# A change to a kernel

A Trainium2 kernel in raw Bass. Each change is traced through the code before it is run; then its result is given, and at the end why.

## The inputs

From the reference program:

~~~python
D_MODEL = 1024
BATCH = 1
SEQ = 256
DEPTH = 2
N_META = 16
ATT_BLOCK = 128
ATT_HEADS = 16
ATT_HEAD_DIM = 64
DN_HEADS = 8
DN_HEAD_DIM = 128
DN_CONV = 4
DN_CHUNK = 64
FFN_DIM = 2816
FFN_CONV = 3
N_ATTN_LAYERS = (DEPTH + 1) // 2
N_DN_LAYERS = DEPTH // 2
ATT_HD = ATT_HEADS * ATT_HEAD_DIM
DN_HD = DN_HEADS * DN_HEAD_DIM
ATT_IN = 4 * ATT_HD + ATT_HEADS
DN_IN = 4 * DN_HD + 2 * DN_HEADS
EPS = 1e-6
NEG = -1e30
N_A = DEPTH // 2
N_B = DEPTH - N_A
H_A = 16
NOPE_A = 64
ROPE_A = 32
V_A = 64
Q_LORA = 768
KV_LORA = 256
WIDTH_A = H_A * V_A
QBLOCK = 128
H_B = 16
HD_B = 64
WIDTH_B = H_B * HD_B
MOBA_BLOCK = 256
MOBA_TOPK = 3
QCHUNK = 8
THETA = 10000.0
LN_EPS = 1e-5
RMS_EPS = 1e-6
ALPHA = (2 * DEPTH) ** 0.25
BETA = (8 * DEPTH) ** (-0.25)
_drawn_inputs = setup_inputs
def setup_inputs(seed=0):
    out = dict(first_inputs(seed))
    for name, value in second_inputs(seed + 1).items():
        if name != "x":
            out[name + "_2"] = value
    return out
def setup_inputs(seed=0):
    import zlib
    import numpy as np
    out = dict(_drawn_inputs(seed))
    spreads = {}
    factors = {'mla_q_norm_2': 8.0, 'mla_kv_norm_2': 8.0}
    for name, (base, spread) in spreads.items():
        noise = np.random.default_rng([zlib.crc32(name.encode()), seed]).standard_normal(out[name].shape)
        drawn = base * np.exp(spread * noise) if base else spread * noise
        out[name] = __import__('jax').numpy.asarray(drawn.astype(out[name].dtype))
    for name, factor in factors.items():
        out[name] = (out[name] * factor).astype(out[name].dtype)
    return out
~~~

## The kernel

This version passes the check below. Parts that the changes do not touch are left out, as marked.

~~~python
from contextlib import ExitStack
import numpy as np
import concourse.bass as bass
from concourse import mybir
F32 = mybir.dt.float32
F32R = mybir.dt.float32r
ALU = mybir.AluOpType
ACT = mybir.ActivationFunctionType
AX = mybir.AxisListType.X
P = 128
D = 1024
KT = D // P
META = 16
SEQ = 256
T = META + SEQ
# ... lines 16 to 19 left out
DNH = 8
C = 96
NC = 3
TP = C * NC
PAD = TP - T
# ... lines 25 to 91 left out
    at, where = 0, {}
# ... lines 93 to 101 left out
    at, where = 0, {}
# ... lines 103 to 116 left out
class Steps:
    def __init__(self, eng, sem):
        self.eng, self.sem, self.base, self.n = eng, sem, 0, 0
    def __call__(self, ins):
        ins.then_inc(self.sem, 1)
# ... lines 122 to 126 left out
        before = self.base + self.n
# ... lines 128 to 132 left out
def wait(eng, sem, value):
    if not isinstance(value, int) or value > 0:
        eng.wait_ge(sem, value)
def build(nc, x, table, params, w, out):
    tcol, tw = table_columns()
    pcol, pw = param_columns()
    unit0, at = {}, 0
# ... lines 140 to 143 left out
    with ctx:
        def sb(name, shape, rows=P):
            return ctx.enter_context(nc.sbuf_tensor(name, [rows, *shape], F32))
        def sem(name):
            return ctx.enter_context(nc.semaphore(name))
        banks = ctx.enter_context(nc.psum_tensor("banks", [P, 8, 512], F32))
        bank = [banks[:, i, :] for i in range(8)]
        ARENA = 73600
        X_AT, O_AT = ARENA, ARENA + 2 * 4 * KT * T
        SLAB = O_AT + 2 * 4 * KT * T
        slab_at = (nc.sbuf_base + 63) // 64 * 64
        ctx.enter_context(nc.sbuf_tensor("slab", [P, SLAB // 4 + 16], F32))
# ... lines 156 to 171 left out
        put_x, put_o = Place(X_AT, O_AT), Place(O_AT, SLAB)
        x_hi, x_lo = put_x("x_hi", [KT, T], dtype=F32R), put_x("x_lo", [KT, T], dtype=F32R)
# ... lines 174 to 198 left out
        act_step, dve_step, pool_step = sem("act_step"), sem("dve_step"), sem("pool_step")
# ... lines 200 to 204 left out
        put = Place(0, ARENA)
# ... lines 206 to 211 left out
        v_f = put("v_f", [T])
        gate, o_tmp = put("gate", [T]), put("o_tmp", [T])
        s_m = put("s_m", [2, 432])
        p_e = put("p_e", [2, 432])
        mx, rs, ri = put("mx", [2, 3]), put("rs", [2, 3]), put("ri", [2, 3])
        pt = put("pt", [2, 384])
        pt0 = put("pt0", [2, T], META)
        sp_a, sp_b, sp_c = (put(n, [T], 64) for n in ("sp_a", "sp_b", "sp_c"))
        rest = put.at
        SC = META + META + P + T
        rows_a = put("rows_a", [2, SC], P, F32R)
        c_2 = put("c_2", [SC])
        put.at = rest
        lat_op = put("lat_hi", [KT, T], dtype=F32R), put("lat_lo", [KT, T], dtype=F32R)
        kr_raw, kr_cos, kr_sin = (put(n, [SEQ]) for n in ("kr_raw", "kr_cos", "kr_sin"))
        q_copied, k_copied = sem("q_copied"), sem("k_copied")
        q_side, k_side = sem("q_side"), sem("k_side")
        qk_root = sem("qk_root")
        q_ready, k_ready, v_ready, gate_ready, th_ready = (sem(n) for n in (
            "q_ready", "k_ready", "v_ready", "gate_ready", "th_ready"))
        vf_ready, vt_done = sem("vf_ready"), sem("vt_done")
        o_ready, lat_ready, lat_hi_ready, lat_t = sem("o_ready"), sem("lat_ready"), sem("lat_hi_ready"), sem("lat_t")
        s_done, s_taken, max_ready, exp_done, p_ready = (sem(n) for n in (
            "s_done", "s_taken", "max_ready", "exp_done", "p_ready"))
        pt_done, pt_taken, o_done, o_taken = (sem(n) for n in ("pt_done", "pt_taken", "o_done", "o_taken"))
        small_done, rows_ready, kr_seen, kr_rot, kr_ready = (sem(n) for n in (
            "small_done", "rows_ready", "kr_seen", "kr_rot", "kr_ready"))
        ln_scaled = sem("ln_scaled")
        z_known, ln_done = sem("z_known"), sem("ln_done")
        put = Place(0, ARENA)
        hid_op = put("hid_hi", [FT, T], dtype=F32R), put("hid_lo", [FT, T], dtype=F32R)
        g_y, u_y, g_e, hid = (put(n, [2, T]) for n in ("g_y", "u_y", "g_e", "hid"))
        prod_ready, hid_hi_ready = sem("prod_ready"), sem("hid_hi_ready")
        tap_ready, conv_done, gelu_done, hid_ready = (sem(n) for n in (
            "tap_ready", "conv_done", "gelu_done", "hid_ready"))
        put = Place(0, ARENA)
        rows_d = put("rows_d", [DNH, TP], dtype=F32R)
        put.at = 0
        d_in = put("d_in", [DNH, TP], C)
        d_tr = put("d_tr", [DNH, TP], C)
        put.at -= 4 * DNH * TP
# ... lines 253 to 259 stand in the diff
        vb_all = put("vb_all", [DNH, NC, P], C)
        later_r = put("later_r", [TP], C, F32R)
        ident_r, gc_neg_r = put("ident_r", [C], C, F32R), put("gc_neg_r", [C], P, F32R)
        bg_two = put("bg_two", [TP])
        bg = put("bg", [TP])
        bg_t = put("bg_t", [NC, 64], C)
        eg_t, nbz = put("eg_t", [NC, DNH], C), put("nbz", [NC, DNH], C)
        g_last = put("g_last", [DNH, NC])
        put_o.at = O_AT
        kd_all = put_o("kd_all", [DNH, NC, P], C)
        g_pad = put_o("g_pad", [TP], 64)
        inv_at = put_o.at
        sd_a, sd_b, sd_c = (put_o(n, [T], 64) for n in ("sd_a", "sd_b", "sd_c"))
        put_o.at = inv_at
# ... lines 274 to 281 stand in the diff
        neg_a = sb("neg_a", [1], 64)
        o_raw = kn_all
        dn = {n: sem("dn_" + n) for n in (
            "tap", "conv", "sq", "ssq", "root", "inv", "gate", "bq", "bk", "row", "diff", "kn", "qn", "vt", "vt_out",
            "kk", "qq", "kt", "kt_out", "dec", "erow", "at", "qk", "qd", "raw", "negexp", "fixed", "two", "rows", "bg", "bgt",
            "pair", "clear", "x", "x_out", "dd", "d", "t", "d_in", "ks", "r", "u", "u_out", "o", "o_out", "s_up", "s_new",
            "osq", "osum", "oroot", "ohi", "olo", "oinv", "onorm", "ospread", "zero", "pads", "bgt_out", "eg", "ot")}
        block = ctx.enter_context(nc.Block())
        out_names = [n for n, kind, _ in STREAM if kind in ("out", "down")]
        out_stage = {n: i for i, n in enumerate(out_names)}
        def chunk(name, u, q):
            return u * 4 + (4 * unit0[name] + q)
        def chunk_width(name, q):
            return CHUNKS[KIND[name]][q]
        def split_hi(act, name, u, q):
            n, wd = chunk(name, u, q), chunk_width(name, q)
            act.wait_ge(loaded[q], u * 16 + 16 * (unit0[name] + 1))
            if unit0[name] or not isinstance(u, int) or u:
                act.wait_ge(chunk_used, n - 3)
            nc.scalar.activation(w_hi[:, q, 0:wd], raw[:, q, 0:wd], ACT.Copy).then_inc(hi_done, 1)
        def split_lo(dve, name, u, q):
            n, wd = chunk(name, u, q), chunk_width(name, q)
            dve.wait_ge(hi_done, n + 1)
            nc.vector.tensor_tensor(w_lo[:, q, 0:wd], raw[:, q, 0:wd], w_hi[:, q, 0:wd].bitcast(F32),
                                    ALU.subtract).then_inc(lo_done, 1)
        def following(name, u):
            if isinstance(u, int) and u == UNITS[name] - 1:
                return (NEXT[name], 0) if name in NEXT else None
            return name, u + 1
        def weights_here(pe, name, u, q):
            pe.wait_ge(lo_done, chunk(name, u, q) + 1)
        def product(dst, q, w0, src, k, cols, first, last, m_cols=P):
            c0, c1 = cols
            hi, lo = w_hi[:, q, w0:w0 + m_cols], w_lo[:, q, w0:w0 + m_cols]
            nc.tensor.matmul(dst, hi, src[0][:, k, c0:c1], start=first, stop=False)
            nc.tensor.matmul(dst, hi, src[1][:, k, c0:c1], start=False, stop=False)
            return nc.tensor.matmul(dst, lo, src[0][:, k, c0:c1], start=False, stop=last)
        @block.sync
        def _(sp):
            half = KT // 2
            sp.dma_start(h[:, 0:half], x[:, 0:half]).then_inc(tokens_in[0], 16)
            sp.dma_start(tab[:, 0:early], table[:, 0:early]).then_inc(s_in, 16)
# ... lines 324 to 365 left out
        def spread_of(cols):
            return banks[:, 4:8, SPREAD_AT:SPREAD_AT + width(cols)]
        def square(act, src, name, j, cols):
            n = sq0[name] + j
            wait(act, sq_used, n - SLOTS + 1)
# ... lines 371 to 384 left out
        def spread_pe(pe, name):
# ... lines 386 to 389 left out
            for g in range(GROUPS):
                r = slice(ROW * g, ROW * (g + 1))
                mm = nc.tensor.matmul(bank[4 + g][:, SPREAD_AT:SPREAD_AT + n_t], ones[r, :], src[r, 0:n_t], start=True, stop=True)
            mm.then_inc(spread_done, 1)
        def prime(act, name):
            n = PRIMES.index(name)
            wait(act, primed, n)
# ... lines 397 to 569 left out
        def out_act(act, wname, norm, cols):
            c0, c1 = cols
            split = out_splits(act, split_hi, wname)
            def tile(j, r):
# ... lines 574 to 579 left out
                wait(act, sq_used, n - 1)
# ... lines 581 to 668 left out
        def pe_project(pe, f, p, aw):
# ... lines 670 to 684 left out
            def queries():
                wait(pe, q_ready, g)
                feature("q", bank[0][:, 0:c1 - c0]).then_inc(chunk_used, 1)
            def keys():
                if f == 1:
                    feature("q1", bank[0][:, 256:512]).then_inc(chunk_used, 1)
                wait(pe, k_ready, g)
# ... lines 692 to 710 left out
            def values():
                wait(pe, v_ready, g)
# ... lines 713 to 717 left out
                for b, (b0, b1) in enumerate(blocks(f)):
                    dst = bank[2][:, b * P:(b + 1) * P]
                    for k in range(n):
                        hi, lo = (t_[:, t0 + k, b0:b0 + P] for t_ in op)
                        wk = slice(w0 + k * P, w0 + (k + 1) * P)
# ... lines 723 to 726 left out
            def gates(part=range(KT)):
                if 0 in part:
                    wait(pe, gate_ready, g)
# ... lines 730 to 742 left out
        def pe_scores(pe, f, p):
# ... lines 744 to 747 left out
            wait(pe, o_taken, g)
            wait(pe, pt_taken, 2 * g)
# ... lines 750 to 757 left out
            for b, ((q0, q1), (s0, s1)) in enumerate(part):
                for hh in range(2):
                    dst, n = bank[5 - hh][:, s0:s1], s1 - s0
                    r = slice(64 * hh, 64 * hh + 64)
# ... lines 762 to 786 left out
        def pe_outputs(pe, f, p):
# ... lines 788 to 790 left out
            if f == 0:
                part = [(slice(0, META), 0, (0, T), None), (slice(0, P), 1, (META, T), (0, 256)),
                        (slice(0, P), 2, (META + P, T), (256, 384))]
            else:
                part = [(slice(0, P), 0, (0, 256), (0, 256)), (slice(0, P), 1, (128, 256), (256, 384))]
# ... lines 796 to 851 left out
        def attention_act(act, st, f):
# ... lines 853 to 878 left out
            def roots(p):
                if f == 0:
                    g = p
                    act.wait_ge(q_side, g + 1)
                    wait(act, q_ready, g)
                    nc.scalar.activation(q_sq[:, 0:n], bank[0][:, 0:n], ACT.Sqrt, bias=eps["rms"], scale=1.0 / 64).then_inc(qk_root, 1)
                    act.wait_ge(k_side, g + 1)
                    wait(act, k_ready, g)
                    nc.scalar.activation(k_sq[:, 0:n], bank[1][:, 0:n], ACT.Sqrt, bias=eps["rms"], scale=1.0 / 64).then_inc(qk_root, 1)
            def exps(p):
                g = p + 8 * f
                for hh in range(2):
                    act.wait_ge(max_ready, 2 * g + hh + 1)
                    bl = list(enumerate(zip(blocks(f), s_cols(f))))
                    for b, ((q0, q1), (s0, s1)) in bl:
                        r = slice(0, q1 - q0)
                        ins = nc.scalar.activation(p_e[r, hh, s0:s1], s_m[r, hh, s0:s1], ACT.Exp, bias=mx[r, hh, b:b + 1],
                                                   scale=SCALE[f], accum_out=rs[r, hh, b:b + 1])
                        if b == len(bl) - 1:
                            ins.then_inc(exp_done, 1)
                        else:
                            st(ins)
# ... lines 901 to 915 left out
            def value_copy(p):
# ... lines 917 to 929 left out
                wait(act, gate_ready, g)
# ... lines 931 to 967 left out
        def attention_dve(dve, st, f):
# ... lines 969 to 972 left out
            def maxima(p):
# ... lines 974 to 976 left out
                for hh in range(2):
                    dve.wait_ge(s_done, 2 * g + hh + 1)
                    src = bank[5 - hh]
                    if f == 0:
                        r = slice(0, META)
# ... lines 982 to 988 left out
                    for b, ((q0, q1), (s0, s1)) in enumerate(zip(blocks(f), sc)):
                        r = slice(0, q1 - q0)
# ... lines 991 to 993 left out
            def norm(p, which):
# ... lines 995 to 1005 left out
                if which == "q":
                    wait(dve, k_ready, g)
# ... lines 1008 to 1017 left out
                src, rr = bank[bk][:, 0:n], slice(0, P)
# ... lines 1019 to 1034 left out
            def bias_rows(p):
                if f == 0:
                    st.settle()
                    for hh in range(2):
                        ins = nc.vector.tensor_scalar(rows_a[:, hh, :], c_2[:], tb("own_head_a")[:, bass.ds(p * 2 + hh, 1)], None,
                                                      ALU.mult)
                    ins.then_inc(rows_ready, 1)
            def probs(p):
                g = p + 8 * f
                for hh in range(2):
# ... lines 1045 to 1047 left out
                    for b, ((q0, q1), (s0, s1)) in enumerate(zip(blocks(f), sc)):
                        r = slice(0, q1 - q0)
                        ins = nc.vector.tensor_scalar(p_e[r, hh, s0:s1], p_e[r, hh, s0:s1], ri[r, hh, b:b + 1], None, ALU.mult)
                        if b == len(sc) - 1:
                            ins.then_inc(p_ready, 1)
            def outputs(p):
                g = p + 8 * f
                dve.wait_ge(o_done, g + 1)
                wait(dve, o_ready, g)
# ... lines 1057 to 1064 left out
            def gates(p):
                g = p + 8 * f
                dve.wait_ge(th_ready, g + 1)
                wait(dve, o_taken, g)
# ... lines 1069 to 1076 left out
            if f == 0:
                z, full = sp_c[0:16], slice(SC - T, SC)
# ... lines 1079 to 1186 left out
        def ffn_dve(dve, st, f):
            o0 = 0 if f == 0 else META
            def step(u, r):
# ... lines 1190 to 1192 left out
                for back in (1, 2):
                    lo = max(o0, back)
                    for half, y in ((0, g_y), (1, u_y)):
                        ins = nc.vector.scalar_tensor_tensor(y[:, r, lo:T], bank[2 * r + half][:, lo - back:T - back],
                                                             conv_w(f, j, half, 2 - back), y[:, r, lo:T], ALU.mult, ALU.add)
                        if back == 1:
                            st(ins)
                        elif half == 1:
                            ins.then_inc(conv_done, 1)
# ... lines 1202 to 1231 left out
        def dn_pe(pe):
# ... lines 1233 to 1235 left out
                for k in range(KT):
                    mm = product(dst[:, 0:T], which, k * P, x_op, k, (0, T), k == 0, k == KT - 1)
                mm.then_inc(chunk_used, 1)
            def head_sum(d, which):
                pos = d + 32 * which
                pe.wait_ge(dn["sq"], 2 * d + which + 1)
                nc.tensor.matmul(bank[7][0:ROWS, 0:T], tb("one_of")[:, ROWS - pos:2 * ROWS - pos], (q_sq, k_sq)[which][:, 0:T],
                                 start=d == 0 and which == 0, stop=d == DNH - 1 and which == 1).then_inc(dn["ssq"], 1)
            def project(d):
                for which in range(4):
                    if which == 3:
                        pe.wait_ge(dn["gate"], d) if d else pe.wait_ge(dn["raw"], 2)
                    elif d >= 2:
                        pe.wait_ge(dn["conv"], 3 * (d - 2) + which + 1)
                    feature(d, which)
                    if d and which < 2:
                        head_sum(d - 1, which)
            def spread(h):
                if h == 0:
                    pe.wait_ge(dn["inv"], 4)
                    pe.wait_ge(dn["rows"], 2)
                    pe.wait_ge(dn["fixed"], 2)
                wait(pe, dn["qn"], h)
                wait(pe, dn["kn"], h)
                nc.tensor.matmul(bank[1][:, 0:T], sel_r[:, h, :], inv_r[:, 1, :], start=True, stop=True).then_inc(dn["bk"], 1)
                nc.tensor.matmul(bank[0][:, 0:T], sel_r[:, h, :], inv_r[:, 0, :], start=True, stop=True).then_inc(dn["bq"], 1)
                wait(pe, dn["dec"], h)
                gc_of = sum_gc_r[:, 0:C]
                nc.tensor.matmul(bank[5][0:C, 0:TP], gc_of, rows_d[:, h, :], start=True, stop=False)
                for c in range(NC):
                    cc = slice(c * C, (c + 1) * C)
                    nc.tensor.matmul(bank[5][0:C, cc], rows_d[:, h, cc], gc_neg_r[:], start=False, stop=False)
                nc.tensor.matmul(bank[5][0:C, 0:TP], ident_r[:], later_r[:], start=False, stop=True).then_inc(dn["diff"], 1)
                wait(pe, dn["erow"], h)
                nc.tensor.matmul(bank[4][:, 0:TP], sum_gc_r, rows_d[:, h, :], start=True, stop=True).then_inc(dn["row"], 1)
            def turn_values(h):
                wait(pe, dn["vt_out"], h)
                if h >= GAP_HEADS:
                    pe.wait_ge(dn["kt_out"], NC * h)
                for c in range(NC):
                    mm = nc.tensor.transpose(bank[2][0:C, c * P:(c + 1) * P], v_all[:, h, c * C:(c + 1) * C], ident)
# ... lines 1277 to 1293 stand in the diff
                    mm = nc.tensor.transpose(bank[2][0:C, c * P:(c + 1) * P], kn_all[:, h, c * C:(c + 1) * C], ident)
                mm.then_inc(dn["kt"], 1)
            small_pe(pe, "w_beta_a", bank[3][:, 0:T], 64)
            for d in range(DNH):
                project(d)
            pe.wait_ge(dn["conv"], 3 * (DNH - 1))
            pe.wait_ge(dn["bg"], 2)
            for c in range(NC):
                mm = nc.tensor.transpose(bank[1][0:C, c * 64:(c + 1) * 64], bg[0:64, c * C:(c + 1) * C], ident[0:64, 0:64])
            mm.then_inc(dn["bgt"], 1)
            for which in range(2):
                head_sum(DNH - 1, which)
            for h in range(GAP_HEADS):
                turn_values(h)
            pe.wait_ge(dn["bgt_out"], 1)
            spread(0)
            for h in range(DNH):
                if h + 1 < DNH:
                    spread(h + 1)
                if h >= GAP_HEADS:
                    turn_values(h)
                prepare(h)
            pe.wait_ge(dn["kt_out"], NC * DNH)
            def x_of(n):
                pe.wait_ge(dn["d_in"], n - DNH + 1)
                wait(pe, dn["x_out"], n - DNH - 1)
                for c in range(NC):
                    cc = slice(c * C, (c + 1) * C)
                    mm = nc.tensor.matmul(bank[n % 2][0:C, cc], a_tr[:, n % DNH, cc], d_in[:, n % DNH, cc], start=True, stop=True)
                mm.then_inc(dn["x"], 1)
            def update(n):
                pe.wait_ge(dn["x_out"], n - DNH + 1)
                pe.wait_ge(dn["d"], n - 1)
                for c in range(NC):
                    cc = slice(c * C, (c + 1) * C)
                    mm = nc.tensor.matmul(bank[2 + n % 2][0:C, cc], x_slot(n)[:, cc], d_tr[:, n % DNH, cc], start=True, stop=True)
                mm.then_inc(dn["dd"], 1)
            def turn(n):
                pe.wait_ge(dn["d"], n + 1)
                wait(pe, dn["d_in"], n - 1)
                for c in range(NC):
                    cc = slice(c * C, (c + 1) * C)
                    mm = nc.tensor.transpose(bank[4 + n % 2][0:C, cc], d_tr[:, n % DNH, cc], ident[0:C, 0:C])
# ... lines 1337 to 1355 left out
            for c in range(NC):
                cc = slice(c * C, (c + 1) * C)
                def first_half(hd):
                    g = c * DNH + hd
                    if c:
                        pe.wait_ge(dn["s_new"], g - DNH + 1)
                        wait(pe, dn["r"], g - 1 - DNH)
                        nc.tensor.matmul(bank[hd % 2][0:C, 0:P], kn_all[:, hd, cc], s_t[:, hd, :], start=True,
                                         stop=True).then_inc(dn["ks"], 1)
                def second_half(hd):
# ... lines 1366 to 1373 left out
                    wait(pe, dn["u_out"], g - 1)
                    nc.tensor.matmul(bank[2 + hd % 2][0:C, 0:P], d_tr[:, hd, cc], rhs, start=True, stop=True).then_inc(dn["u"], 1)
                def third(hd):
                    g = c * DNH + hd
                    pe.wait_ge(dn["u_out"], g + 1)
                    wait(pe, dn["o_out"], g - 1)
                    if c:
                        nc.tensor.matmul(bank[4 + hd % 2][:, 0:C], s_t[:, hd, :], qd_all[:, hd, cc], start=True, stop=False)
                    nc.tensor.matmul(bank[4 + hd % 2][:, 0:C], u_st[:, hd % 2, :], qk_all[:, hd, cc], start=c == 0,
                                     stop=True).then_inc(dn["o"], 1)
                    if c < NC - 1:
                        wait(pe, dn["s_new"], g - 1)
# ... lines 1386 to 1396 left out
            def spread_o(hd):
                n_t, (b0, at) = width(TAIL), O_SPREAD[hd]
                for g in range(GROUPS):
                    r = slice(ROW * g, ROW * (g + 1))
# ... lines 1401 to 1428 left out
        def dn_act(act, st):
            bb = slice(32, 40)
# ... lines 1431 to 1433 left out
            nc.scalar.activation(bg[0:8, PAD:TP], bank[3][0:8, 0:T], ACT.Copy).then_inc(dn["raw"], 1)
            def tap(d, which, dst):
                act.wait_ge(chunk_used, chunk("w_dn", d, which) + 1)
                nc.scalar.activation(dst[:, d, PAD:TP], dn_bank(d, which)[:, 0:T], ACT.Copy,
                                     scale=dn_conv_w(d, which, 3)).then_inc(dn["tap"], 1)
            def silu_sq(d, which, y, s):
                act.wait_ge(dn["conv"], 3 * d + which + 1)
                st(nc.scalar.activation(y[:, d, PAD:TP], y[:, d, PAD:TP], ACT.Silu))
                st.settle()
                wait(act, dn["ssq"], 2 * (d - 1) + which + 1)
                nc.scalar.activation(s[:, 0:T], y[:, d, PAD:TP], ACT.Square).then_inc(dn["sq"], 1)
            def project(d):
                after = following("w_dn", d)
                tap(d, 0, qd_all)
                split_hi(act, *after, 0)
                tap(d, 1, kn_all)
                silu_sq(d, 0, qd_all, q_sq)
                split_hi(act, *after, 1)
                tap(d, 2, v_all)
                silu_sq(d, 1, kn_all, k_sq)
                split_hi(act, *after, 2)
                act.wait_ge(dn["conv"], 3 * d + 3)
                st(nc.scalar.activation(v_all[:, d, PAD:TP], v_all[:, d, PAD:TP], ACT.Silu))
# ... lines 1457 to 1468 left out
            def fixed_operands():
# ... lines 1470 to 1474 left out
                nc.scalar.activation(bg[0:8, PAD:TP], bg[0:8, PAD:TP], ACT.Sigmoid).then_inc(dn["bg"], 1)
# ... lines 1476 to 1478 left out
            def decays(h):
                act.wait_ge(dn["diff"], h + 1)
                wait(act, dn["qk"], h - 1)
                wait(act, dn["kt_out"], NC * (h - 1))
                nc.scalar.activation(dec[:, h % 2, :], bank[5][0:C, 0:TP], ACT.Exp).then_inc(dn["dec"], 1)
                act.wait_ge(dn["row"], h + 1)
                wait(act, dn["qd"], h - 1)
                st.settle()
                nc.scalar.activation(e_row[:, h % 2, :], bank[4][:, 0:TP], ACT.Exp).then_inc(dn["erow"], 1)
                act.wait_ge(dn["erow"], h + 1)
                st(nc.scalar.activation(g_last[:, h, :], e_row[:, h % 2, :].rearrange("p (c t) -> p c t", c=NC)[:, :, C - 1],
                                        ACT.Copy))
            def key_copies(h):
                act.wait_ge(dn["kt"], h + 1)
                act.wait_ge(dn["dec"], h + 1)
                for c in range(NC):
                    nc.scalar.activation(kd_all[:, h, c, :], bank[2][0:C, c * P:(c + 1) * P], ACT.Copy,
                                         scale=dec[:, h % 2, (c + 1) * C - 1:(c + 1) * C]).then_inc(dn["kt_out"], 1)
# ... lines 1497 to 1508 left out
            nc.scalar.activation(bg_t[:], bank[1][0:C, 0:NC * 64], ACT.Copy).then_inc(dn["bgt_out"], 1)
# ... lines 1510 to 1512 left out
            nc.scalar.activation(eg_t[:], bg_t[:, :, 32:40], ACT.Exp).then_inc(dn["eg"], 1)
# ... lines 1514 to 1520 left out
            for n in range((LEVELS - 1) * DNH):
                act.wait_ge(dn["t"], n + 1)
                src, dst = by_chunk(bank[4 + n % 2][0:C, 0:TP]), by_chunk(d_in[:, n % DNH, :])
# ... lines 1524 to 1526 left out
            for c in range(NC):
                for hd in range(DNH + (1 if c < NC - 1 else 2)):
                    if hd < DNH:
# ... lines 1530 to 1534 left out
                        nc.scalar.activation(u_st[:, hd % 2, :], bank[2 + hd % 2][0:C, 0:P], ACT.Copy,
                                             scale=bg_t[:, c, hd:hd + 1]).then_inc(dn["u_out"], 1)
# ... lines 1537 to 1541 left out
                    if c == NC - 1 and hd >= 2:
                        act.wait_ge(dn["o_out"], 2 * DNH + hd - 1)
                        wait(act, dn["osum"], hd - 3)
                        nc.scalar.activation(sq[:, hd % 2, TAIL[0]:T], o_raw[:, hd - 2, PAD + TAIL[0]:TP],
# ... lines 1546 to 1553 left out
        def dn_dve(dve, st):
            bb = slice(32, 40)
# ... lines 1556 to 1559 left out
            def conv(d, which, y):
                dve.wait_ge(dn["tap"], 3 * d + which + 1)
                for back in (1, 2, 3):
                    ins = nc.vector.scalar_tensor_tensor(y[:, d, PAD + back:TP], dn_bank(d, which)[:, 0:T - back],
                                                         dn_conv_w(d, which, 3 - back), y[:, d, PAD + back:TP], ALU.mult, ALU.add)
                    if back < 3:
                        st(ins)
                        st.settle()
                    else:
                        ins.then_inc(dn["conv"], 1)
            def project(d):
                after = following("w_dn", d)
                conv(d, 0, qd_all)
                split_lo(dve, *after, 0)
                conv(d, 1, kn_all)
                split_lo(dve, *after, 1)
                conv(d, 2, v_all)
                split_lo(dve, *after, 2)
                split_lo(dve, *after, 3)
            def gates():
                dve.wait_ge(dn["negexp"], 1)
                st(nc.vector.tensor_scalar(neg_a[bb], neg_a[bb], -1.0, None, ALU.mult))
                dve.wait_ge(ln_done, 2)
                st(nc.vector.scalar_tensor_tensor(sd_c[bb], sd_c[bb], 0.0, sd_a[bb], ALU.max, ALU.add))
                st.settle()
                st(nc.vector.tensor_scalar(g_pad[bb, PAD:TP], sd_c[bb], neg_a[bb], None, ALU.mult))
                st.settle()
                for c in range(NC):
                    cc = slice(c * C, (c + 1) * C)
                    ins = nc.vector.tensor_tensor_scan(bg[bb, cc], one_row[bb, 0:C], g_pad[bb, cc], 0.0, ALU.mult, ALU.add)
                    st(ins) if c < NC - 1 else ins.then_inc(dn["bg"], 1)
            def two_parts():
                dve.wait_ge(dn["bg"], 2)
                st.settle()
                st(nc.vector.tensor_copy(rows_d[0:64, 0, :], bg[0:64]))
                st.settle()
                st(nc.vector.tensor_copy(bg_two[0:64], rows_d[0:64, 0, :].bitcast(F32)))
                st(nc.vector.tensor_tensor(bg_two[64:128], bg[0:64], rows_d[0:64, 0, :].bitcast(F32), ALU.subtract))
            def own_rows():
                st.settle()
                nc.vector.tensor_tensor(rows_d[:], bg_two[:].unsqueeze(1).to_broadcast([P, DNH, TP]),
                                        tb("own_head").unsqueeze(2).to_broadcast([P, DNH, TP]), ALU.mult).then_inc(dn["rows"], 1)
            def selectors():
                nc.vector.tensor_tensor(sel_r[:], ones.unsqueeze(1).to_broadcast([P, DNH, P]),
                                        tb("own_head").unsqueeze(2).to_broadcast([P, DNH, P]), ALU.mult).then_inc(dn["rows"], 1)
            def inverses():
                dve.wait_ge(dn["root"], 1)
                st(nc.vector.reciprocal(rstd[0:ROWS, 0:T], root[0:ROWS, 0:T]))
                dve.wait_ge(dn["pads"], 1)
                st.settle()
                for which in range(2):
                    r = slice(32 * which, 32 * which + 8)
                    nc.vector.tensor_copy(inv_r[r, which, :], rstd[r, 0:T]).then_inc(dn["inv"], 1)
                for which in range(2):
                    r, lo = slice(32 * which, 32 * which + 8), slice(64 + 32 * which, 72 + 32 * which)
                    dve.wait_ge(dn["inv"], which + 1)
                    nc.vector.tensor_tensor(inv_r[lo, which, :], rstd[r, 0:T], inv_r[r, which, :].bitcast(F32),
                                            ALU.subtract).then_inc(dn["inv"], 1)
                dve.wait_ge(dn["eg"], 1)
                st(nc.vector.tensor_scalar(nbz[:], eg_t[:], -1.0, None, ALU.mult))
            def normalise(h):
# ... lines 1621 to 1628 stand in the diff
                dve.wait_ge(dn["dec"], h + 1)
# ... lines 1630 to 1643 stand in the diff
                    gates()
                if d == 4:
                    two_parts()
                if d == 5:
                    own_rows()
                if d == 6:
                    selectors()
            inverses()
            normalise(0)
            for h in range(DNH):
                if h + 1 < DNH:
                    normalise(h + 1)
                prep(h)
            st.settle()
            dve.wait_ge(dn["kt_out"], NC * DNH)
            for n in range(DNH):
                dve.wait_ge(dn["pair"], n + 1)
                nc.vector.tensor_tensor(by_chunk(d_tr[:, n, :]), tb("ident_c").unsqueeze(1).to_broadcast([C, NC, C]),
                                        by_chunk(x_st[:, n % 4, :]), ALU.subtract).then_inc(dn["d"], 1)
            for n in range(DNH, LEVELS * DNH + 1):
                if n < LEVELS * DNH:
                    lv = n // DNH
                    dve.wait_ge(dn["clear"], lv)
                    wait(dve, dn["dd"], n - DNH - 1)
                    dve.wait_ge(dn["x"], n - DNH + 1)
                    masks = tb("levels")[:, (lv - 1) * C:lv * C].unsqueeze(1).to_broadcast([C, NC, C])
                    nc.vector.tensor_tensor(lower(by_chunk(x_slot(n)), lv), lower(by_chunk(bank[n % 2][0:C, 0:TP]), lv),
                                            lower(masks, lv), ALU.mult).then_inc(dn["x_out"], 1)
                if n > DNH:
                    k, lv = n - 1, (n - 1) // DNH
                    dve.wait_ge(dn["dd"], k - DNH + 1)
                    nc.vector.tensor_tensor(upper(by_chunk(d_tr[:, k % DNH, :]), lv), upper(by_chunk(d_tr[:, k % DNH, :]), lv),
                                            upper(by_chunk(bank[2 + k % 2][0:C, 0:TP]), lv), ALU.subtract).then_inc(dn["d"], 1)
            for c in range(NC):
                def residual(hd):
                    g = (c - 1) * DNH + hd
                    dve.wait_ge(dn["ks"], g + 1)
                    dve.wait_ge(dn["u"], c * DNH + hd - 1)
                    nc.vector.scalar_tensor_tensor(r_st[:, hd % 2, :], bank[hd % 2][0:C, 0:P], nbz[:, c, hd:hd + 1],
                                                   vb_all[:, hd, c, :], ALU.mult, ALU.add).then_inc(dn["r"], 1)
                def state(hd):
                    g = c * DNH + hd
# ... lines 1686 to 1689 left out
                        nc.vector.scalar_tensor_tensor(s_t[:, hd, :], s_t[:, hd, :], g_last[:, hd, c:c + 1],
                                                       bank[6 + hd % 2][:, 0:P], ALU.mult, ALU.add).then_inc(dn["s_new"], 1)
                def gated(hd):
                    dve.wait_ge(dn["o_out"], 2 * DNH + hd + 1)
                    nc.vector.tensor_tensor(o_gate[:, hd, TAIL[0]:T], o_raw[:, hd, PAD + TAIL[0]:TP], o_gate[:, hd, TAIL[0]:T],
                                            ALU.mult).then_inc(dn["ot"], 1)
                for hd in range(DNH + (2 if c < NC - 1 else 4)):
                    if hd < DNH and c:
                        residual(hd)
                    if 2 <= hd < DNH + 2 and c < NC - 1:
                        state(hd - 2)
                    if c == NC - 1 and hd >= 4:
                        gated(hd - 4)
            dve.wait_ge(dn["oroot"], 1)
            n_t = width(TAIL)
            nc.vector.reciprocal(rstd[:, 0:n_t], root[:, 0:n_t]).then_inc(dn["oinv"], 1)
            dve.wait_ge(dn["ot"], DNH)
            for hd in range(DNH + 1):
                if hd < DNH:
                    dve.wait_ge(dn["ospread"], DNH if hd else 1)
                    b0, at = O_SPREAD[hd]
                    o_cols = grouped(o_gate[:, hd, TAIL[0]:T])
                    nc.vector.scalar_tensor_tensor(o_cols, o_cols, pr("o_gain"), banks[:, b0:b0 + 4, at:at + n_t],
                                                   ALU.mult, ALU.mult).then_inc(dn["onorm"], 1)
                if hd:
                    dve.wait_ge(dn["ohi"], hd)
                    nc.vector.tensor_tensor(o_lo[:, hd - 1, TAIL[0]:T], o_gate[:, hd - 1, TAIL[0]:T],
                                            o_hi[:, hd - 1, TAIL[0]:T].bitcast(F32), ALU.subtract).then_inc(dn["olo"], 1)
            out_dve(dve, "w_dn_out")
        def by_chunk(ap):
            return ap.rearrange("p (c t) -> p c t", c=NC)
        def x_slot(n):
            return x_st[:, n // DNH % 2 * 2 + n % 2, :]
        def half_of(ap, lv, which):
            b = 1 << lv
            if C % (2 * b):
                return ap[:, :, 0:b] if which == 0 else ap[:, :, b:min(2 * b, C)]
            return ap.rearrange("p c (n a b) -> p c n a b", a=2, b=b)[:, :, :, which, :]
        def lower(ap, lv):
            return half_of(ap, lv, 0)
        def upper(ap, lv):
# ... lines 1731 to 1737 stand in the diff
                    pool.wait_ge(dn["d"], n - 3)
                nc.gpsimd.tensor_tensor(by_chunk(x_st[:, n % 4, :]), by_chunk(a_tr[:, n, :]),
                                        tb("pairs").unsqueeze(1).to_broadcast([C, NC, C]), ALU.mult).then_inc(dn["pair"], 1)
            for lv in range(1, LEVELS):
                pool.wait_ge(dn["d"], DNH)
                if lv >= 3:
                    pool.wait_ge(dn["dd"], (lv - 2) * DNH)
                half = lv % 2 * 2
                nc.gpsimd.memset(x_st[:, half:half + 2, :], 0.0).then_inc(dn["clear"], 1)
        def latent_pe(pe):
            c0, c1 = META, T
            two_products(pe, "w_latent", (bank[0][:, c0:c1], bank[1][:, c0:c1]), (c0, c1), X_BASE["post3"])
            lat_sum(pe, 0)
            for j in range(2, KT):
                pe.wait_ge(sq_ready, sq0["lat_q"] + j - 1)
                weights_here(pe, "w_latent", j // 4, j % 4)
                for k in range(KT):
                    if j == KT - 1 and k == KT // 2:
                        spread_pe(pe, "lat_q")
                    mm = product(bank[j % 2][:, c0:c1], j % 4, k * P, x_op, k, (c0, c1), k == 0, k == KT - 1)
                mm.then_inc(chunk_used, 1)
                lat_sum(pe, j - 1)
            lat_sum(pe, KT - 1)
            small_pe(pe, "w_k_rope", bank[3][:, c0:c1], P)
            pe.wait_ge(lat_t, QL)
            spread_pe(pe, "lat_kv")
            pe.wait_ge(kr_seen, 1)
            nc.tensor.matmul(bank[3][:, c0:c1], tb("rot32"), kr_raw[:], start=True, stop=True).then_inc(kr_rot, 1)
        def lat_sum(pe, j):
            if j < QL:
                sum_tile(pe, "lat_q", j, QL, (META, T), where=7)
            else:
                sum_tile(pe, "lat_kv", j - QL, KVL, (META, T), where=2)
        z_lat = sem("z_lat")
        def latent_act(act, st):
            c0, c1 = META, T
            x_split_act(act, h, (c0, c1), X_BASE["post3"], (h_ready, 3 * KT))
            split = out_splits(act, split_hi, "w_latent")
            def tile(j):
                act.wait_ge(chunk_used, out_tile_done("w_latent", j))
                nc.scalar.activation(m[:, j, c0:c1], bank[j % 2][:, c0:c1], ACT.Copy).then_inc(z_lat, 1)
# ... lines 1779 to 1922 left out
            st(nc.vector.memset(rs[:], 1.0))
            st(nc.vector.memset(mx[:], 0.0))
            st.settle()
            dve.wait_ge(s_in, 32)
            for q in range(4):
                split_lo(dve, "w_forget", 0, q)
            pre_norm_dve(dve, st, "pre0", gains["pre0"], FULL)
            small_splits(dve, split_lo, "w_forget")
            attention_dve(dve, st, 0)
            out_dve(dve, "w_attn_out")
            dve.wait_ge(m_ready, KT)
            post_norm_dve(dve, st, "post0", gains["post0"], FULL)
            dve.wait_ge(h_ready, 8)
            pre_norm_dve(dve, st, "pre1", gains["pre1"], FULL)
            ffn_dve(dve, st, 0)
            dve.wait_ge(m_ready, 2 * KT)
            post_norm_dve(dve, st, "post1", gains["post1"], FULL)
            dve.wait_ge(h_ready, 16)
            pre_norm_dve(dve, st, "pre2", gains["pre2"], FULL)
            dn_dve(dve, st)
            dve.wait_ge(m_ready, 3 * KT)
            post_norm_dve(dve, st, "post2", gains["post2"], TAIL)
            dve.wait_ge(h_ready, 24)
            pre_norm_dve(dve, st, "pre3", gains["pre3"], TAIL)
            ffn_dve(dve, st, 1)
            dve.wait_ge(m_ready, 4 * KT)
            post_norm_dve(dve, st, "post3", gains["post3"], LAST)
            latent_dve(dve, st)
            st(nc.vector.memset(rs[:], 1.0))
            st(nc.vector.memset(mx[:], 0.0))
            st.settle()
            attention_dve(dve, st, 1)
            ln_dve(dve, st, "w_mla_out", 1)
            attention_dve(dve, st, 2)
            ln_dve(dve, st, "w_moba_out", 2)
        @block.gpsimd
        def _(pool):
            ffn_pool(pool, 0)
            pool.wait_ge(chunk_used, chunk("w_down0", KT - 1, 3) + 1)
            nc.gpsimd.memset(bg[:], 0.0)
            nc.gpsimd.memset(g_pad[:], 0.0)
            nc.gpsimd.memset(qd_all[:, :, 0:PAD], 0.0)
# ... lines 1965 to 1971 stand in the diff
    f32 = np.float32
    def cols(wm, c0, n):
        b = wm[:, c0:c0 + n]
        return b.reshape(b.shape[0] // P, P, n).transpose(1, 0, 2).reshape(P, -1)
    def units(lists):
        return np.ascontiguousarray(np.stack([np.concatenate(x, 1) for x in lists])).astype(f32, copy=False)
    def outs(wm):
        return units([[cols(wm, (4 * u + q) * P, P) for q in range(4)] for u in range(2)])
    w = {}
    wa = inp["attn_w_in"][0]
    w["w_attn"] = units([[cols(wa, s * D + p * P, P) for s in range(4)] for p in range(PAIRS)])
    w["w_attn_out"] = outs(inp["attn_w_out"][0])
    wd = inp["dn_w_in"][0]
    w["w_dn"] = units([[cols(wd, s * D + p * P, P) for s in range(4)] for p in range(DNH)])
    w["w_dn_out"] = outs(inp["dn_w_out"][0])
    for f in range(2):
        up, down = inp["ffn_w_up"][f], inp["ffn_w_down"][f]
        w[f"w_up{f}"] = units([[cols(up, half * FFN + (2 * u + r) * P, P) for r in range(2) for half in range(2)]
                               for u in range(FT // 2)])
        w[f"w_down{f}"] = units([[cols(down, j * P, P)] for j in range(KT)])
    wm = inp["mla_w_in_2"][0]
    w["w_latent"] = outs(wm[:, 0:D])
    uq, ukv = inp["mla_w_uq_2"][0], inp["mla_w_ukv_2"][0]
    def gather(wm_, parts):
        return cols(np.concatenate([wm_[:, c:c + n] for c, n in parts], 1), 0, sum(n for _, n in parts))
    w["w_mla"] = units([[
        gather(uq, [(2 * p * 96, 96), (2 * p * 96 + 80, 16), (2 * p * 96 + 64, 16)]),
        gather(uq, [((2 * p + 1) * 96 + 64, 32), ((2 * p + 1) * 96 + 80, 16), ((2 * p + 1) * 96 + 64, 16),
                    ((2 * p + 1) * 96, 64)]),
        gather(ukv, [((2 * p + i) * 128, 64) for i in range(2)]),
        gather(ukv, [((2 * p + i) * 128 + 64, 64) for i in range(2)]),
        cols(wm, D + 32 + p * P, P)] for p in range(PAIRS)])
    w["w_mla_out"] = outs(inp["mla_w_o_2"][0])
    kv, wi = inp["moba_w_kv_2"], inp["moba_w_in_2"][0]
    w["w_moba"] = units([[cols(wi, p * P, P), cols(kv, p * P, P), cols(kv, D + p * P, P), cols(wi, D + p * P, P)]
                         for p in range(PAIRS)])
    w["w_moba_out"] = outs(inp["moba_w_o_2"][0])
    where, width = param_columns()
    par = np.zeros((P, width), f32)
    def put(name, a, r0=0):
        at, n = where[name]
        a = a.reshape(a.shape[0], -1)
        assert a.shape[1] == n, (name, a.shape, n)
        par[r0:r0 + a.shape[0], at:at + n] = a
# ... lines 2016 to 2047 left out
        rows, at, n = table_columns()[0][name]
# ... lines 2049 to 2058 left out
~~~

## The check

Each version is built for the chip and then run in the instruction-level simulator with its race detector on. The run must end, and the outputs must be finite and agree with the reference within bounds. A version can fail by a data race, a semaphore race, a deadlock, NaN or inf, wrong values, a read of memory that it has not written, or a refusal by the build. The simulator fills memory that was never written with NaN and refuses most reads of bytes that still belong to an earlier tile.

## Change 1, to the kernel above

~~~diff
--- before.py
+++ after.py
@@ -253,7 +253,9 @@
         sel_r = put("sel_r", [DNH, P], dtype=F32R)
         put.at += 4 * DNH * (TP - P)
         a_tr = put("a_tr", [DNH, TP], C)
-        kn_all, qd_all = put("kn_all", [DNH, TP]), put("qd_all", [DNH, TP])
+        kq_all = put("kq_all", [DNH, 2, TP])
+        kn_all, qd_all = kq_all[:, :, 0, :], kq_all[:, :, 1, :]
+        kq_psum = banks[0:C, 6:8, :].rearrange("p b t -> p (b t)")[:, 0:NC * 2 * P].rearrange("p (c t) -> p c t", c=NC)
         qk_all = put("qk_all", [DNH, TP], C)
         put.at -= 4 * DNH * TP
         v_all = put("v_all", [DNH, TP])
@@ -274,8 +276,8 @@
         inv_r = put_o("inv_r", [2, T], dtype=F32R)
         put_x.at = X_AT
         x_st = put_x("x_st", [4, TP], C)
-        q_st, e_row, dec = put_x("q_st", [2, TP]), put_x("e_row", [2, TP]), put_x("dec", [2, TP], C)
-        put_x.at -= 3 * 4 * 2 * TP
+        e_row, dec = put_x("e_row", [2, TP]), put_x("dec", [2, TP], C)
+        put_x.at -= 2 * 4 * 2 * TP
         s_t = put_x("s_t", [DNH, P])
         r_st, u_st = put_x("r_st", [2, P], C), put_x("u_st", [2, P], C)
         o_gate = m
@@ -1277,17 +1279,13 @@
                 mm.then_inc(dn["vt"], 1)
             def prepare(h):
                 pe.wait_ge(dn["kn"], h + 1)
+                pe.wait_ge(dn["qn"], h + 1)
                 wait(pe, dn["at"], h)
-                for c in range(NC):
-                    cc = slice(c * C, (c + 1) * C)
-                    mm = nc.tensor.matmul(bank[6][0:C, cc], kn_all[:, h, cc], kn_all[:, h, cc], start=True, stop=True)
-                mm.then_inc(dn["kk"], 1)
-                pe.wait_ge(dn["qn"], h + 1)
                 wait(pe, dn["qk"], h)
                 for c in range(NC):
                     cc = slice(c * C, (c + 1) * C)
-                    mm = nc.tensor.matmul(bank[7][0:C, cc], kn_all[:, h, cc], q_st[:, h % 2, cc], start=True, stop=True)
-                mm.then_inc(dn["qq"], 1)
+                    mm = nc.tensor.matmul(kq_psum[:, c, 0:2 * C], kn_all[:, h, cc], kq_all[:, h, :, cc], start=True, stop=True)
+                mm.then_inc(dn["kk"], 1)
                 pe.wait_ge(dn["vt_out"], max(h + 1, GAP_HEADS))
                 wait(pe, dn["kt_out"], NC * h)
                 for c in range(NC):
@@ -1621,8 +1619,7 @@
                 dve.wait_ge(dn["bk"], h + 1)
                 nc.vector.tensor_tensor(kn_all[:, h, PAD:TP], kn_all[:, h, PAD:TP], bank[1][:, 0:T], ALU.mult).then_inc(dn["kn"], 1)
                 dve.wait_ge(dn["bq"], h + 1)
-                wait(dve, dn["qd"], h - 1)
-                nc.vector.scalar_tensor_tensor(q_st[:, h % 2, PAD:TP], qd_all[:, h, PAD:TP], P ** -0.5, bank[0][:, 0:T],
+                nc.vector.scalar_tensor_tensor(qd_all[:, h, PAD:TP], qd_all[:, h, PAD:TP], P ** -0.5, bank[0][:, 0:T],
                                                ALU.mult, ALU.mult).then_inc(dn["qn"], 1)
             def prep(h):
                 dve.wait_ge(dn["kk"], h + 1)
@@ -1630,14 +1627,13 @@
                 dve.wait_ge(dn["bgt_out"], 1)
                 for c in range(NC):
                     cc = slice(c * C, (c + 1) * C)
-                    ins = nc.vector.scalar_tensor_tensor(a_tr[:, h, cc], bank[6][0:C, cc], bg_t[:, c, h:h + 1], dec[:, h % 2, cc],
+                    ins = nc.vector.scalar_tensor_tensor(a_tr[:, h, cc], kq_psum[:, c, 0:C], bg_t[:, c, h:h + 1], dec[:, h % 2, cc],
                                                          ALU.mult, ALU.mult)
                     st(ins) if c < NC - 1 else ins.then_inc(dn["at"], 1)
                 dve.wait_ge(dn["erow"], h + 1)
                 dve.wait_ge(dn["qn"], h + 1)
-                nc.vector.tensor_tensor(qd_all[:, h, :], q_st[:, h % 2, :], e_row[:, h % 2, :], ALU.mult).then_inc(dn["qd"], 1)
-                dve.wait_ge(dn["qq"], h + 1)
-                nc.vector.tensor_tensor(qk_all[:, h, :], bank[7][0:C, 0:TP], dec[:, h % 2, :], ALU.mult).then_inc(dn["qk"], 1)
+                nc.vector.tensor_tensor(qd_all[:, h, :], qd_all[:, h, :], e_row[:, h % 2, :], ALU.mult).then_inc(dn["qd"], 1)
+                nc.vector.tensor_tensor(by_chunk(qk_all[:, h, :]), kq_psum[:, :, C:2 * C], by_chunk(dec[:, h % 2, :]), ALU.mult).then_inc(dn["qk"], 1)
             for d in range(DNH):
                 project(d)
                 if d == 3:
@@ -1731,7 +1727,6 @@
             return half_of(ap, lv, 1)
         def dn_pool(pool):
             pool.wait_ge(chunk_used, chunk("w_dn", DNH - 1, 3) + 1)
-            nc.gpsimd.memset(q_st[:, :, 0:PAD], 0.0).then_inc(dn["pads"], 1)
             for n in range(DNH):
                 pool.wait_ge(dn["at"], n + 1)
                 if n >= 4:
@@ -1965,7 +1960,7 @@
             nc.gpsimd.memset(kn_all[:, :, 0:PAD], 0.0)
             nc.gpsimd.memset(v_all[:, :, 0:PAD], 0.0).then_inc(dn["zero"], 1)
             pool.wait_ge(dn["bg"], 2)
-            nc.gpsimd.memset(inv_r[:].bitcast(F32), 0.0)
+            nc.gpsimd.memset(inv_r[:].bitcast(F32), 0.0).then_inc(dn["pads"], 1)
             dn_pool(pool)
             ffn_pool(pool, 1)
 def lay_out(inp):
~~~

### Trace

1. Hunks in order.
 - Arena: `kq_all [DNH,2,TP]` replaces separate `kn_all` and `qd_all`, which become strided views; `kq_psum` is a view of banks 6 and 7.
 - X region: `q_st` goes; `e_row`, `dec` move down by one slot; rewind is `2*4*2*TP`.
 - `prepare`: the kk and qq products become one matmul per chunk, N=192, incrementing `kk`; `qq` is no longer used in the printed lines.
 - `normalise`: the q result goes in place into `qd_all`; the `qd` wait goes.
 - `prep`: reads `kq_psum`; `qd_all` is scaled in place; the `qq` wait goes.
 - Pool: the `q_st` pad memset goes; `pads` moves to the `inv_r` memset.

2. PSUM geometry. Two banks flatten to 1024 columns; `0:NC*2*P` is 0:768, giving chunks of 256. Outputs cover columns 0..191 (bank 6), 256..447 (bank 6), and 512..703 (bank 7, columns 0..191). Does any output cross a bank? No: chunk 2 begins exactly at 512. Each matmul has start and stop, so chunk 1 clearing bank 6's bits hurts nothing in chunk 0: the Trainium skill's PSUM page says only bits are cleared, not data, and no later matmul adds onto chunk 0's data.

3. Operands of the matmul. Stationary `kn_all[:, h, cc]` is [128,96] with row step 1. Moving `kq_all[:, h, :, cc]` is [128,2,96] with steps 288 and 1, 192 elements in the order k then q. The output is [96,192]. Output columns 0..95 are K'K and 96..191 are K'Q, matching the reads `0:C` and `C:2*C`. Partitions come from dim 0 in each operand. The ranks differ (3-D moving, 2-D output) while the counts agree at 192; the printed lines show no other matmul of that form, so a small builder risk remains.

4. DVE operands. `kq_psum[:, :, C:2*C]` is [96,3,96] and spans banks 6 and 7; the skill's advanced page says TRN2 allows reading multiple PSUM banks with one instruction. It is the only PSUM input; `by_chunk(dec)` and `by_chunk(qk_all[:, h, :])` are [96,3,96] in SBUF. `by_chunk` is defined later in `build`, but is resolved when `dn_dve` is called, as other lines of that function already do.

5. Does PE overwrite banks 6/7 while DVE reads them? `prepare(h)` has `wait(pe, dn["at"], h)` and `wait(pe, dn["qk"], h)`. For h=0 both are void; for h=1 both need 1; for h=7 both need 7. `at` rises on the last chunk read and `qk` on the later read spanning both banks. DVE reads only after `kk` >= h+1, raised by the last of three matmuls, and the TensorE page says matmuls complete in program order. Closed for first, middle and last heads.

6. Bank 7 before head 0. It holds the `head_sum` result, read for the roots. `prepare(0)` now writes bank 7 after `qn` >= 1. `qn` follows `bq`, which follows `inv` >= 4, which follows `root` >= 1. The old bank 7 write stood behind the same wait. Bank 6 was guarded by `kn` >= 1 and now also by `qn`, a stronger guard.

7. In-place q. ACT writes `qd_all` by Silu and reads it by Square; `sq` leads to `ssq`, `root`, `inv`, `bq`, so the new write in `normalise` comes after both. PE reads it after `qn` >= h+1. DVE then multiplies by `e_row` in place: could this strike PE's read? `prep(h)` begins with `dve.wait_ge(dn["kk"], h + 1)`, so the three reads have ended. DVE's own read-after-write is held by `dve.wait_ge(dn["qn"], h + 1)`, the completion the vector page asks for. Input and output views coincide exactly, with no partial shift.

8. The pads. Matmul reads columns 0..15 of q, formerly zeroed in `q_st`. Who writes them now? Pool: `memset(qd_all[:, :, 0:PAD], 0.0)`, before the `kn_all` and `v_all` memsets, the last of which raises `zero`. Projection writes only `PAD:TP`. The wait on `zero` is in left-out lines, but Pool's later `inv_r` memset raises `pads`, and DVE waits for it before `inv`, upstream of every q read. Memsets of one queue touch disjoint buffers; ordinary compute gives each core its own partitions and it takes the instructions in turn, so the chain covers the q pads as well as the k pads. Scaling keeps the pad at zero provided `e_row` is finite, as the old product also required.

9. `pads` moved. `inverses()` waits for 1 before writing `inv_r`. The `inv_r` memset now raises it directly, so the clear precedes the copies. It still stands behind `bg` >= 2. The removed memset also carried a `chunk_used` wait ahead of `pads`; `inverses` waits for `root`, needing the final `head_sum` which PE issues after all projections. The increment count remains one.

10. X region offsets, in bytes from X_AT: `x_st` 0..4608, `e_row` 4608..6912, `dec` 6912..9216, `s_t` 4608..8704, `r_st` 8704..9728, `u_st` 9728..10752. `x_hi` ends at 8704, with `x_lo` after it. The first `e_row` and `dec` writes follow `row` and `diff`, issued by PE after all its x reads. Is `s_t` written while `e_row` or `dec` is live? ACT's `dec` reads raise `kt_out`, and DVE waits for `NC * DNH` = 24. ACT's `g_last` read of `e_row` precedes the last `key_copies` work or later ACT work; the chunk phase starts only after all the inversion levels, whose turns pass through ACT. The exact first `s_t` write is partly left out, but that chain stands before it.

11. Does `qk_all` overwrite `v_all`, which shares its bytes? `turn_values(h)` is issued before `prepare(h)`, for early heads before the loop. `kk` for h therefore proves those transposes complete, as `qq` did. The arena total is unchanged: two [8,288] arrays equal one [8,2,288].

12. Deadlock by hand. PE: spread(0), spread(1), prepare(0). DVE: normalise(0), normalise(1), prep(0). Spread(1) needs `qn` 1 and `dec` 1; normalise(1) needs `bq` 2; prepare(0) needs `qn` 1; prep(0) needs `kk` 1. Next, spread(2) needs `qn` 2 and `dec` 2, and of `qk` decays(1) needs only 0. Decays(2) needs `qk` 1 from prep(0). At h=7 no spread remains, and prepare(7) needs `qn` 8 and `qk` 7, both earlier. The merged `qn` wait sits where normalise has already been fed by spread, so no cycle forms.

13. Weighing. No hazard was found. The riskiest new access is the in-place scaling of `qd_all` against PE's read, closed by the `kk` wait in `prep`. Residual risk is the builder's view of the 3-D moving operand and the unseen lines. The forecast is that the version passes.

Verdict before the run: it passes the check (chance of passing: 88 in 100).

### Result

The version passed the check.

## Why change 1 passed

A near version failed with a data race:

~~~text
RaceCondition: Single-core race (core 0)
WRITE(inv_r_107) without proper synchronization with prior op WRITE(inv_r_107) which is Pool instruction #33, but this WRITE is only synchronized with Pool instructions through #32.
Prior Instruction I-12152 :  PL Memset wait:S[dn_bg]>=2 out=[dt.float32@inv_r_107_set:[[544, 128], [1, 544]]] mode=Const constant=0 
Current Instruction I-10520 : DVE TensorCopy wait:S[dve_step]>=233 out=[dt.float32r@inv_r_107_set:[[544, 8], [1, 272]]] in=[dt.float32@rstd_set:[[272, 8], [1, 272]]]  update:S[dn_inv]++1
~~~

From that version to this one:

~~~diff
--- before.py
+++ after.py
@@ -1604,4 +1604,5 @@
                 dve.wait_ge(dn["root"], 1)
                 st(nc.vector.reciprocal(rstd[0:ROWS, 0:T], root[0:ROWS, 0:T]))
+                dve.wait_ge(dn["pads"], 1)
                 st.settle()
                 for which in range(2):
@@ -1960,5 +1961,5 @@
             nc.gpsimd.memset(v_all[:, :, 0:PAD], 0.0).then_inc(dn["zero"], 1)
             pool.wait_ge(dn["bg"], 2)
-            nc.gpsimd.memset(inv_r[:].bitcast(F32), 0.0)
+            nc.gpsimd.memset(inv_r[:].bitcast(F32), 0.0).then_inc(dn["pads"], 1)
             dn_pool(pool)
             ffn_pool(pool, 1)
~~~

The easiest place to break was the order between Pool's clear of `inv_r` and the DVE copies into it. Before the change, `pads` was raised by the `q_st` memset in `dn_pool`, which Pool issued after the `inv_r` memset. That memset is deleted here, so its increment had to move: `nc.gpsimd.memset(inv_r[:].bitcast(F32), 0.0).then_inc(dn["pads"], 1)`. `inverses` keeps `dve.wait_ge(dn["pads"], 1)` ahead of the first `inv_r` copy.

The near version lacks both the increment and the wait. Its message names the pair: Pool Memset I-12152 (#33), held only by `dn_bg` >= 2, and DVE TensorCopy I-10520, ordered with Pool only through #32. Instruction #32 is likely the `v_all` pad memset that raises `zero`. The other DVE waits, `root` included, do not prove that #33 has ended. The rule, that two engines' writes of the same bytes need an ordering chain, comes from the message.

The other new hazards close in the code. PE's merged product waits for `at` and `qk` before it rewrites banks 6 and 7. DVE scales `qd_all` in place only after `kk` >= h+1, which follows PE's reads. The q pads are zeroed by Pool's earlier `memset(qd_all[:, :, 0:PAD], 0.0)`.

The trace in hindsight. The forecast was right. Step 9 decided it: the moved increment makes `pads` cover the `inv_r` clear directly. Steps 5, 7 and 8 close the shared banks, the in-place scaling and the q pads.



The pass settles step 3's doubt about a 3-D moving operand with a 2-D output for the build and the simulator. The chip was not run. Step 10's first `s_t` write and step 2's claim that no later matmul adds onto chunk 0's data rested partly on left-out lines. Step 3's doubt was a guess about the builder.

To carry over. When a deleted instruction carried a semaphore increment, list every earlier write on its queue that the increment also covered, here the `inv_r` memset, and check that the moved increment and its wait still stand between that write and the other engine's write.
